# A change to a kernel

A Trainium2 kernel in raw Bass. Each change is traced through the code before it is run; then its result is given, and at the end why.

## The inputs

From the reference program:

~~~python
D_MODEL = 1024
BATCH = 1
SEQ = 512
DEPTH = 2
HEAD_DIM = 64
A_HEADS = 8
B_HEADS = 4
DILATED_CONFIGS = ((128, 1), (512, 4), (2048, 16))
MAX_WINDOW = 2048
Q_BLOCK = 128
A_WIDTH = A_HEADS * HEAD_DIM
B_QK_WIDTH = B_HEADS * 2 * HEAD_DIM
B_V_WIDTH = B_HEADS * 2 * HEAD_DIM
ATTN_IN = 3 * A_WIDTH + 2 * B_QK_WIDTH + B_V_WIDTH
ATTN_OUT = A_WIDTH + B_V_WIDTH
ATTN_SPLITS = (A_WIDTH, 2 * A_WIDTH, 3 * A_WIDTH, 3 * A_WIDTH + B_QK_WIDTH, 3 * A_WIDTH + 2 * B_QK_WIDTH)
LRU_WIDTH = D_MODEL
LRU_BLOCKS = 8
LRU_BLOCK_WIDTH = LRU_WIDTH // LRU_BLOCKS
LRU_C = 8.0
REC_CONV = 4
FFN_DIM = 3 * D_MODEL
FFN_CONV = 3
N_EVEN = (DEPTH + 1) // 2
N_ODD = DEPTH // 2
NORM_EPS = 1e-6
NEG_INF = -1e30
CHUNK = 64
A_HEADS_2 = 4
A_W = A_HEADS_2 * HEAD_DIM
A_LEFT_CHUNKS = 8
A_MAX_REL = 128
B_Q_LORA = 256
B_KV_LORA = 128
B_NOPE = 64
B_ROPE = 32
B_V = 64
ROPE_THETA = 10000.0
C_HEADS = 4
C_W = C_HEADS * HEAD_DIM
FORGET_BIAS_MEAN = 3.0
CONV_CH = 256
CONV_K = 31
N_BRANCH = 4
def setup_inputs(seed=0):
    out = dict(first_inputs(seed))
    for name, value in second_inputs(seed + 1).items():
        if name != "x":
            out[name + "_2"] = value
    return out
def setup_inputs(seed=0):
    import zlib
    import numpy as np
    out = dict(_drawn_inputs(seed))
    spreads = {}
    factors = {'a_q_norm': 8.0,
     'a_k_norm': 8.0,
     'b_q_norm': 3.624,
     'b_k_norm': 3.981,
     'b_sub_norm': 3.399,
     'b_lam_q1': 8.0,
     'rec_norm': 4.439,
     'rec_gate_a_b': 8.0,
     'rec_gate_x_b': 8.0,
     'ffn_conv_b': 4.51,
     'b_gate_2': 8.0,
     'rel_bias_2': 5.346,
     'g_q_lat_2': 8.0,
     'g_kv_lat_2': 8.0,
     'b_dw_2': 4.952,
     'g_conv_ln_2': 9.099,
     'b_conv_ln_2': 26.928,
     'b_forget_2': 34.472,
     'g_ffn_2': 2.755}
    for name, (base, spread) in spreads.items():
        noise = np.random.default_rng([zlib.crc32(name.encode()), seed]).standard_normal(out[name].shape)
        drawn = base * np.exp(spread * noise) if base else spread * noise
        out[name] = __import__('jax').numpy.asarray(drawn.astype(out[name].dtype))
    for name, factor in factors.items():
        out[name] = (out[name] * factor).astype(out[name].dtype)
    return out
~~~

## The kernel

This version passes the check below. Parts that the changes do not touch are left out, as marked.

~~~python
import math
from contextlib import ExitStack
import numpy as np
import concourse.bass as bass
from concourse import mybir
F32 = mybir.dt.float32
F32R = mybir.dt.float32r
I32 = mybir.dt.int32
ALU = mybir.AluOpType
ACT = mybir.ActivationFunctionType
P = 128
S = 512
NB = 4
SLAB = 1024
NSLAB = 470
NRAW = 3
NPAIR = 3
LAG = 2
EPS = 1e-6
BIG = 1e30
# ... lines 21 to 24 left out
    def tick(self, *events, by=1):
        self.n += by
        for event in events:
            self.at[event] = self.n
        return self.sem, by
class Blank:
    def then_inc(self, sem, by):
        pass
    def wait_ge(self, sem, value):
        pass
# ... lines 35 to 41 left out
    def wait_ge(self, signal, event=None):
        value = signal.n if event is None else signal.at[event] if self.counted else signal.at.get(event, 0)
        if self.seen.get(signal, 0) < value:
            self.seen[signal] = value
            self.on.wait_ge(signal.sem, value)
# ... lines 47 to 63 left out
    ident = np.eye(P, dtype=np.float32)
# ... lines 65 to 70 left out
    chunk = np.where((u - 384) // 64 <= p // 64, 0.0, BIG).astype(np.float32)
    rope = np.zeros((P, 4), np.float32)
# ... lines 73 to 78 left out
    common = np.concatenate([ident, blocks, causal, chunk, rope], 1).astype(np.float32)
# ... lines 80 to 88 left out
def program(nc, x_in, small_in, fixed_in, heads_in, rel_in, pos_in, out):
    lay, nsmall = small_layout()
    ctx = ExitStack()
    with ctx:
# ... lines 93 to 96 left out
        def signal(name):
            return Signal(sem(name))
# ... lines 99 to 102 left out
        hT = sb("hT", [P, 8, S])
        xs = sb("xs", [P, 16, S], F32R)
        with nc.sbuf_tensor("att", [P, 32, S], F32) as att:
# ... lines 106 to 108 left out
        raw = sb("raw", [P, NRAW, SLAB])
        w_hi = sb("w_hi", [P, NPAIR, SLAB], F32R)
        w_lo = sb("w_lo", [P, NPAIR, SLAB], F32R)
        pbuf = sb("pbuf", [P, 6, S])
        aug = sb("aug", [P, 2, S])
        btab = sb("btab", [P, 2, S])
        tmp = sb("tmp", [P, 10, S])
        rp = sb("rp", [P, S])
        rt = sb("rt", [P, S])
        ones = sb("ones", [P, 4, P])
        common = sb("common", [P, 1284])
        small = sb("small", [P, nsmall])
        spb = sb("spb", [P, 5, 8])
        hb = sb("hb", [P, 16])
        banks = [ctx.enter_context(nc.psum_tensor(f"ps{i}", [P, S], F32)) for i in range(8)]
        ident = common[:, 0:128]
# ... lines 125 to 128 left out
        one1024, one256, one128, one1 = (ones[:, i, :] for i in range(4))
        eps = tiny[:, 0:1]
# ... lines 131 to 133 left out
        rtok = tiny[:, 10:14]
# ... lines 135 to 138 left out
        def col(name, i=0, p0=0, p1=P):
            at = lay[name][0] + i
            return small[p0:p1, at:at + 1]
# ... lines 142 to 149 stand in the diff
        product = signal("product")
        mean = signal("mean")
        score, turned, mixed = signal("score"), signal("turned"), signal("mixed")
        w_high = signal("w_high")
        high = signal("high")
        squared, rooted = signal("squared"), signal("rooted")
# ... lines 156 to 159 left out
        summed = signal("summed")
        inverse = signal("inverse")
        scaled = signal("scaled")
        least = signal("least")
        weight = signal("weight")
        resid = signal("resid")
        taps = signal("taps")
        vec = signal("vec")
        step = signal("step")
        ready = signal("ready")
        w_low = signal("w_low")
        pool = signal("pool")
# ... lines 172 to 177 stand in the diff
        def put(key, width, spec, group):
            if at_slab["at"] + width > SLAB:
                if at_slab["end"] is not None:
                    closes.add(at_slab["end"])
# ... lines 182 to 188 left out
        def mat(name, layer, c0, kn=8, segs=None, lead=()):
# ... lines 190 to 200 left out
        def attention_steps(stage, units, beside, behind=None):
            n_blocks = NB * units
            steps, later = [], []
            late = None
            for n in range(n_blocks + LAG):
                due, later = later[:1], later[1:]
                if n < n_blocks:
                    steps.append(("score", n))
                if 0 <= n - 1 < n_blocks:
                    steps.append(("weigh", n - 1))
                steps += beside.get(n, [])
                steps += due
                if n >= LAG:
                    steps.append(("turn", n - LAG))
                    if late is not None:
                        steps.append(("mix", late))
# ... lines 217 to 236 left out
        def unit_steps(p):
            return [("qk", (p, i, j)) for i in range(2) for j in range(2)]
        def vb_steps(half):
            return [("vb", (half, i, j)) for i in range(2) for j in range(2)]
        def behind_next(p, after):
            return [[after[0], ("qk_root", p), ("qk_norm", p)], [after[1], ("qk_turn", p)], [after[2]], [after[3]]]
        before0 = unit_steps(0)
        for p in range(2):
            after = unit_steps(p + 1)
            before0 += after[:1] + [("qk_root", p), ("qk_norm", p)] + after[1:] + [("qk_turn", p)]
        after = unit_steps(3)
        parts0 = [[after[0], ("qk_root", 2), ("qk_norm", 2)], [after[1]], [after[2]], [after[3], ("qk_turn", 2)]]
        for p, after in ((3, unit_steps(4)), (4, unit_steps(5)), (5, vb_steps(0))):
            parts0 += behind_next(p, after)
        parts0 += [[f] for f in unit_steps(6)] + behind_next(6, unit_steps(7))
        beside0 = {}
        for i, part in enumerate(parts0):
            beside0.setdefault(0 if i < 2 else i - 1 if i < 6 else i - 2, []).extend(part)
# ... lines 255 to 266 left out
            return pairs.index((n // 4, n % 4 // 2)), n % 2
        forget = ["gather"] + [None] * 5 + ["f0", "f1", "f2", "f3", "f4", "back"] + [None] * 5 + ["sums"]
# ... lines 269 to 277 stand in the diff
        for n, g in enumerate([(0, c) for c in (0, 1, 4, 5, 2, 3, 6, 7)] + [(1, c) for c in range(7)]):
            beside2[12 + n] = [("gated", g)]
        behind2 = {}
        for i, f in enumerate(forget):
            if f:
                behind2.setdefault(4 + i * 8 // len(forget), []).append(("forget", f))
        for i, f in enumerate(tap_list[:50]):
            behind2.setdefault(10 + i * 16 // 50, []).append(f)
        steps2 = before2 + attention_steps("second", 6, beside2, behind2)
        rest = tap_list[50:]
        for i, g in enumerate([(1, 7), (2, 0), (2, 1)]):
            steps2 += rest[4 * i:4 * i + 4] + [("gated", g)]
        for c, what in enumerate(["conv_mean", "conv_var", "conv_norm", "conv_out"]):
            steps2 += [("gated", (2, 2 + c)), (what, 0)]
        steps2 += [("gated", (2, c)) for c in range(6, 8)]
        gate_order = [a for what, a in steps2 if what == "gated"] + [(3, c) for c in range(8)]
        gate_seat = {a: i for i, a in enumerate(gate_order)}
        def first_slot(u):
# ... lines 296 to 305 left out
        def tensor(T):
            pe = T.on
            free = [None] * 8
            ring = {"banks": [5, 6, 7], "i": -1}
# ... lines 310 to 313 left out
            def wait_bank(bank):
                if free[bank] is not None:
                    T.wait_ge(*free[bank])
            def linear(bank, group, specs, rhs, operand, k0=0, k1=None, between=None):
                k1 = len(specs) if k1 is None else k1
                for k in range(k0, k1):
                    key = (group, k)
# ... lines 321 to 323 left out
                    wh = w_hi[:, slab % NPAIR, at:at + P]
# ... lines 325 to 344 left out
            def root(m):
                T.wait_ge(summed, (m, 7))
                T.wait_ge(ready, "ones")
                wait_bank(7)
                sum_over(7, ("root", m), one1024, [tmp[:, 0, :]])
                free[7] = (rooted, ("root", m))
# ... lines 351 to 423 left out
            def token_unit(key, j, bank, c0):
                name, i = key[:-1], key[-1]
                for k in range(8):
                    if (name, k) not in place:
# ... lines 428 to 446 stand in the diff
            def qk(p, i, j):
                kind, half = pairs[p]
# ... lines 449 to 451 left out
            def qk_turn(p):
                for c in range(2):
                    bank = pair_banks[p][c]
                    for b in range(NB):
                        T.wait_ge(scaled, ("qk", p, b // 2))
                        T.wait_ge(l_common, "common")
                        if b == 0:
                            wait_bank(bank)
                        t = pe.transpose(banks[bank][:, P * b:P * b + P],
# ... lines 461 to 466 stand in the diff
            T.wait_ge(vec, "lam_products")
            T.wait_ge(ready, "ones")
            pe.matmul(banks[7][:, 0:2], one1, lp, start=True, stop=True).then_inc(*mean.tick("lam"))
            free[7] = (act, "lam")
            T.wait_ge(summed, (0, 7))
# ... lines 472 to 563 left out
            def rec_out(o, k0, k1):
# ... lines 565 to 574 left out
            for o in range(2, 6):
                rec_out(o, 0, 3)
            for k in range(3, 6):
# ... lines 578 to 584 stand in the diff
            network(1, 3)
            def hybrid(L):
# ... lines 587 to 592 left out
                def c_head(n, c0):
# ... lines 594 to 726 left out
                for part in range(2):
# ... lines 728 to 733 left out
                    for o in range(8):
                        bank = (0, 1, 2, 3)[o % 4]
                        linear(bank, ("down2", L, part, o), mat("w_down_2", L, P * o, 32)[16 * part:16 * part + 16],
                               [hi_lo(hid, k) for k in range(16)],
                               lambda k: T.wait_ge(low, ("hid2", L, 16 * part + k)))
# ... lines 739 to 745 stand in the diff
            def slab_high(n):
                A.wait_ge(l_slab[n % NRAW], n)
                if n >= NPAIR:
                    A.wait_ge(product, ("slab", n - NPAIR))
                ac.activation(w_hi[:, n % NPAIR, :], raw[:, n % NRAW, :], ACT.Copy).then_inc(*w_high.tick(n))
            def weights(group, k0=0):
                for n in opens.get((group, k0), ()):
                    while high_done["n"] < min(n + NPAIR, NSLAB):
                        slab_high(high_done["n"])
                        high_done["n"] += 1
            def unit_weights(group, i):
# ... lines 757 to 772 stand in the diff
                    A.wait_ge(mean, ("square", c - 3) if c > 2 else "tokens")
                    ac.activation(tmp[:, c % 3, :], hT[:, c, :], ACT.Square).then_inc(*squared.tick(("x", m, c)))
                elif c == 0:
                    if m:
                        A.wait_ge(mean, ("root", m - 1) if m > 1 else "tokens")
                    ac.activation(tmp[:, 0, :], hT[:, c, :], ACT.Square).then_inc(*squared.tick(("x", m, c)))
                else:
# ... lines 780 to 785 stand in the diff
                if m > 1:
                    A.wait_ge(inverse, ("root", m - 1))
                ac.activation(tmp[:, 3, :], banks[7][:], ACT.Sqrt, bias=eps, scale=1.0).then_inc(*rooted.tick(("root", m)))
            def copy(dst, src, event, scale=1.0):
                ac.activation(dst, src, ACT.Copy, scale=scale).then_inc(*moved.tick(event))
# ... lines 791 to 799 left out
            def unturn(stage, n, mine):
                i, u = n % NB, n // NB
                for k in mine:
                    A.wait_ge(turned, (stage, n, k))
                    if i == 0 and u:
                        A.wait_ge(mixed, (stage, u - 1))
# ... lines 806 to 821 stand in the diff
                if j == 0:
                    return
                A.wait_ge(product, ("qk", p, i))
                if p:
                    A.wait_ge(summed, ("qk", p - 1, i))
                ac.activation(tmp[:, 4 + i, :], banks[pair_banks[p][i]][:], ACT.Square).then_inc(*squared.tick(("qk", p, i)))
            def qk_root(p):
                A.wait_ge(vec, ("qk_mean", p))
                ac.activation(head_sum[p % 2], head_sum[p % 2], ACT.Sqrt).then_inc(*rooted.tick(("qk", p)))
            def qk_turn(p):
# ... lines 832 to 901 left out
            def network(L, m):
                bc = lay["ffn_conv_b"][0] + 48 * L
                wc = lay["ffn_conv_w"][0] + 144 * L
                for part in range(2):
                    for c in range(12 * part, 12 * part + 12):
                        for half in range(2):
# ... lines 908 to 914 left out
                            ac.activation(tmp[:, 4 + j % 6, :], banks[j % 6][:], ACT.Identity,
                                          bias=small[:, bc + ch:bc + ch + 1],
                                          scale=small[:, wc + 3 * ch + 2:wc + 3 * ch + 3]).then_inc(
                                *act.tick(("up", L, c, half)))
                        g = tmp[:, 4 + 2 * c % 6, :]
                        A.wait_ge(taps, ("up", L, c, 0))
                        ac.activation(g, g, ACT.Gelu_apprx_tanh).then_inc(*act.tick(("gelu", L, c)))
                        A.wait_ge(vec, ("hid", L, c))
                        if part:
                            A.wait_ge(product, ("down", L, 0, 7))
# ... lines 925 to 935 stand in the diff
                        square_chunk(m + 1, 7)
            network(0, 1)
            def rec_gate(c):
                A.wait_ge(scaled, ("rec_g", c))
                ac.activation(att[:, c, :], banks[2 * (c % 2)][:], ACT.Gelu_apprx_tanh).then_inc(*act.tick(("rec_g", c)))
            def rec_in(c):
                A.wait_ge(scaled, ("rec_x", c))
                ac.activation(att[:, 8 + c, :], banks[2 * (c % 2) + 1][:], ACT.Identity, bias=col("rec_conv_b", c),
                              scale=col("rec_conv_w", 4 * c + 3)).then_inc(*act.tick(("rec_x", c)))
# ... lines 945 to 947 left out
            def ring(c):
                return tuple(att[:, 20 + (3 * c + i) % 12, :] for i in range(3))
# ... lines 950 to 958 left out
            def rec_t(c):
                e, t, gi = ring(c)
                A.wait_ge(vec, "softplus")
                A.wait_ge(act, ("rec_a", c))
                ac.activation(t, e, ACT.Tanh, bias=sp8[:, c:c + 1], scale=sp8[:, c:c + 1]).then_inc(*act.tick(("rec_t", c)))
            def rec_2(tiles):
                for c in tiles:
                    e = ring(c)[0]
                    A.wait_ge(act, ("rec_t", c))
# ... lines 968 to 979 stand in the diff
                    root(2)
                rec_2(roots_of.get(c, ()))
                if c >= 5:
                    rec_4(c - 5)
                weights(("rec_x", c))
                if c < 7:
                    rec_gate(c)
                if c:
# ... lines 988 to 1000 stand in the diff
            weights(("rec_a", 7))
            weights(("rec_i", 7))
# ... lines 1003 to 1015 stand in the diff
                    square_chunk(3, o - 1)
            square_chunk(3, 7)
            network(1, 3)
            def hybrid(L):
                m = 4 + 2 * L
                def gated(n, c):
# ... lines 1022 to 1027 left out
                    ac.activation(tmp[:, 6 + i % 2, :], banks[bank_of["gate", L, n, c]][:], ACT.Sigmoid,
                                  bias=col("b_gate", 32 * L + 8 * n + c)).then_inc(*act.tick(("gate", L, n, c)))
# ... lines 1030 to 1032 left out
                for what, a in steps2:
# ... lines 1034 to 1040 left out
                    elif what == "latent_norms":
                        for which in range(2):
                            A.wait_ge(mean, ("latent", L, which))
                            ac.activation(tmp[:, 4 + which, :], banks[bank_of["latent_norm", L, which]][:], ACT.Sqrt,
                                          bias=eps, scale=1.0).then_inc(*rooted.tick(("latent", L, which)))
                    elif what == "latent_parts":
                        for n in ((0, 1), (2,))[a]:
                            A.wait_ge(vec, ("lat", L, n))
# ... lines 1049 to 1054 stand in the diff
                    elif what == "b_key":
                        weights(("b_key", L, a))
                        if a % 2:
                            A.wait_ge(product, ("b_key", L, a))
# ... lines 1059 to 1067 left out
                    elif what == "d_input":
                        c, half = a
                        weights(("d", L, c, half))
                        if half:
# ... lines 1072 to 1078 stand in the diff
                    elif what == "conv_var":
                        for c in range(2):
                            A.wait_ge(vec, ("centred", L, c))
                            ac.activation(tmp[:, 1 + c, :], dcon[:, c, :], ACT.Square).then_inc(*squared.tick(("conv", L, c)))
                    elif what == "conv_norm":
                        A.wait_ge(mean, ("conv_var", L))
                        ac.activation(tmp[:, 4, :], banks[0][:], ACT.Sqrt, bias=eps, scale=1.0).then_inc(
                            *rooted.tick(("conv", L)))
                    elif what == "conv_out":
                        for c in range(2):
                            A.wait_ge(vec, ("normed", L, c))
                            ac.activation(tmp[:, 8 + c, :], dcon[:, c, :], ACT.Silu, bias=col("b_conv_ln", 2 * L + c),
                                          scale=col("g_conv_ln", 2 * L + c)).then_inc(*act.tick(("silu", L, c)))
# ... lines 1092 to 1122 left out
                for part in range(2):
# ... lines 1124 to 1134 left out
                    for o in range(8):
                        weights(("down2", L, part, o))
                        if o and part:
                            square_chunk(m + 1, o - 1)
                    if part:
# ... lines 1140 to 1149 stand in the diff
            ve = V.on
            def chain(t):
                t.then_inc(*step.tick())
            def take_low(pair, src, event):
                V.wait_ge(high, event)
                ve.tensor_tensor(pair[1], src, pair[0].bitcast(F32), ALU.subtract).then_inc(*low.tick(event))
            def chunk(m, c):
# ... lines 1157 to 1163 stand in the diff
                    mine = True
                else:
                    mine = False
                if gname:
# ... lines 1168 to 1174 stand in the diff
                        V.wait_ge(squared, ("x", m, c))
                    if c > 1:
                        V.wait_ge(summed, (m, c - 1))
                    else:
                        V.wait_ge(squared, ("x", m, 0))
                    ve.tensor_tensor(tmp[:, 0, :], tmp[:, 0, :], tmp[:, 1 + c % 2, :], ALU.add).then_inc(
                        *summed.tick((m, c)))
# ... lines 1182 to 1195 left out
            def root(m):
                V.wait_ge(rooted, ("root", m))
                ve.reciprocal(rt[:], tmp[:, 3, :]).then_inc(*inverse.tick(("root", m)))
            def scale(bank, group, m, event):
# ... lines 1200 to 1255 left out
            ve.memset(ones[:, 0, :], 1.0 / 1024)
            ve.memset(ones[:, 1, :], 1.0 / 256)
# ... lines 1258 to 1264 stand in the diff
            ve.tensor_scalar(gqb, col("b_q_norm"), -0.125, None, ALU.mult)
            ve.tensor_scalar(gs, col("b_sub_norm"), 0.8, None, ALU.mult).then_inc(*vec.tick("gains"))
            l0 = lay["lam"][0]
            ve.tensor_tensor(lp[:, 0:1], small[:, l0:l0 + 1], small[:, l0 + 1:l0 + 2], ALU.mult)
            ve.tensor_tensor(lp[:, 1:2], small[:, l0 + 2:l0 + 3], small[:, l0 + 3:l0 + 4], ALU.mult).then_inc(
# ... lines 1270 to 1288 left out
            def qk_norm(p):
# ... lines 1290 to 1413 left out
                ve.tensor_scalar(ang, ang, -3.1415925, None, ALU.max).then_inc(*vec.tick("angles"))
# ... lines 1415 to 1459 left out
            def ring(c):
                return tuple(att[:, 20 + (3 * c + i) % 12, :] for i in range(3))
# ... lines 1462 to 1466 left out
            def rec_3(c):
                e, t, gi = ring(c)
                V.wait_ge(act, ("rec_u", c))
                V.wait_ge(vec, ("rec_g", c))
                ve.tensor_tensor(gi, gi, banks[6 + c % 2][:], ALU.mult).then_inc(*vec.tick(("rec_v", c)))
                chain(ve.scalar_tensor_tensor(out=t, in0=e, scalar=1.0, in1=t, op0=ALU.add, op1=ALU.mult))
                V.wait_ge(vec, ("rec_v", c))
                ve.scalar_tensor_tensor(out=gi, in0=e, scalar=1.0, in1=gi, op0=ALU.add, op1=ALU.mult).then_inc(
                    *vec.tick(("rec_w", c)))
                V.wait_ge(step)
                chain(ve.tensor_scalar(t, t, -1.0, 1.0, ALU.mult, ALU.add))
# ... lines 1478 to 1483 stand in the diff
                if c >= 4:
                    rec_3(c - 4)
                scale(2 * (c % 2), ("rec_g", c), 2, ("rec_g", c))
# ... lines 1487 to 1496 stand in the diff
                m = 4 + 2 * L
                def c_head(n):
                    V.wait_ge(product, ("c_head", L, n))
                    V.wait_ge(inverse, ("root", m))
                    ve.scalar_tensor_tensor(out=att[:, n, :], in0=banks[bank_of["c_head", L, n]][:],
                                            scalar=-0.125 if n % 4 < 2 else 1.0, in1=rt[:], op0=ALU.mult,
                                            op1=ALU.mult).then_inc(*scaled.tick(("c_head", L, n)))
# ... lines 1504 to 1560 left out
                            ve.tensor_copy(att[0:64, 12 + a, :], banks[bank_of["b_key", L, a]][0:64, :]).then_inc(
                                *vec.tick(("b_key", L, a)))
                    elif what == "b_values":
                        V.wait_ge(product, ("b_values", L, 0))
                        ve.tensor_copy(att[:, 20, :], banks[bank_of["b_values", L, 0]][:]).then_inc(*vec.tick(("b_values", L, 0)))
# ... lines 1566 to 1664 left out
                for part in range(2):
                    for c in range(16 * part, 16 * part + 16):
# ... lines 1667 to 1670 left out
                        V.wait_ge(inverse, ("root", m))
                        if c >= 6:
                            V.wait_ge(low, ("hid2", L, c - 6))
                        ve.scalar_tensor_tensor(out=b, in0=banks[c % 6][:], scalar=0.0, in1=rt[:], op0=ALU.max,
                                                op1=ALU.mult).then_inc(*scaled.tick(("up2", L, c)))
                        V.wait_ge(act, ("up2", L, c))
                        take_low(hi_lo(hid, c % 16), b, ("hid2", L, c))
# ... lines 1678 to 1688 stand in the diff
            def slab_low(n):
                G.wait_ge(w_high, n)
                gp.tensor_tensor(w_lo[:, n % NPAIR, :], raw[:, n % NRAW, :], w_hi[:, n % NPAIR, :].bitcast(F32),
                                 ALU.subtract).then_inc(*w_low.tick(n))
            def weights(group, k0=0):
                for n in opens.get((group, k0), ()):
                    while low_done["n"] < min(n + NPAIR, NSLAB):
                        slab_low(low_done["n"])
                        low_done["n"] += 1
# ... lines 1698 to 1701 left out
            def rec_3(c):
                q = tmp[:, 4 + c % 4, :]
                G.wait_ge(vec, ("rec_scan", c))
                G.wait_ge(act, ("rec_g", c))
                gp.tensor_tensor(q, att[:, 8 + c, :], att[:, c, :], ALU.mult).then_inc(*pool.tick(("rec_h", c)))
            def rec_4(c):
                q = tmp[:, 4 + c % 4, :]
# ... lines 1709 to 1714 stand in the diff
                if c >= 5:
                    rec_4(c - 5)
                if c >= 4:
                    rec_3(c - 4)
                weights(("rec_x", c))
                if c:
# ... lines 1721 to 1739 stand in the diff
                for what, a in steps2:
                    if what == "latent":
# ... lines 1742 to 1765 left out
        def sync(Y):
            sy = Y.on
            fetched = {"n": 0}
            def fetch(n):
                if n >= NRAW:
                    Y.wait_ge(w_low, n - NRAW)
                sy.dma_start(raw[:, n % NRAW, :], w_in[n]).then_inc(*l_slab[n % NRAW].tick(n, by=16))
# ... lines 1773 to 1778 left out
            def table(i, src, event, dst):
                sy.dma_start(dst, src).then_inc(*l_table[i].tick(event, by=16))
            last_use = {2: (3, None), 3: (7, None), 4: (11, 0), 5: (11, 1), 6: (15, 0), 7: (15, 1)}
            def first_tables(u):
                for k, i in enumerate(first_slot(u)):
                    if u >= 2:
# ... lines 1785 to 1793 stand in the diff
                    until(("qk", a[0]))
            first_tables(0)
# ... lines 1796 to 1804 left out
            for L in range(2):
# ... lines 1806 to 1814 left out
                for what, a in steps2:
# ... lines 1816 to 1830 left out
                    elif what == "forget":
# ... lines 1832 to 1842 left out
                        elif a == "sums":
                            Y.wait_ge(vec, ("sums", L))
                            Y.wait_ge(vec, ("aug", L))
                            for h in range(4):
                                p0 = 64 * (h % 2) + 32 * (h // 2)
                                sy.dma_start(aug[p0:p0 + 1, 0, :], tmp[h:h + 1, 5, :]).then_inc(*l_aug.tick(by=16))
                                sy.dma_start(aug[p0 + 1:p0 + 2, 1, :], tmp[h:h + 1, 4, :]).then_inc(*l_aug.tick(L, by=16))
            while fetched["n"] < NSLAB:
                fetch(fetched["n"])
# ... lines 1852 to 1858 stand in the diff
        for engine in (tensor, scalar, vector, gpsimd, sync):
            engine(Engine(Blank(), False))
# ... lines 1861 to 1878 left out
def kernel(**inputs):
# ... lines 1880 to 1882 left out
    lay, nsmall = small_layout()
    small = np.zeros((P, nsmall), np.float32)
# ... lines 1885 to 1907 left out
    common, heads = fixed_tables()
# ... lines 1909 to 1916 left out
    weights = np.zeros((NSLAB, P, SLAB), np.float32)
# ... lines 1918 to 1930 left out
~~~

## The check

Each version is built for the chip and then run in the instruction-level simulator with its race detector on. The run must end, and the outputs must be finite and agree with the reference within bounds. A version can fail by a data race, a semaphore race, a deadlock, NaN or inf, wrong values, a read of memory that it has not written, or a refusal by the build. The simulator fills memory that was never written with NaN and refuses most reads of bytes that still belong to an earlier tile. The race detector takes semaphore waits and drains, with what follows from them, as order. Queue order serves between TensorE's matmuls and transposes, except in the row-tile case below; on another engine it does not order a compute instruction's write after an earlier compute instruction's read, whatever the distance. It also counts as data races, when nothing orders them, two engines on one PSUM bank and 32-partition quadrant, reads included; two matmuls from different row tiles of one tiling mode into one bank and quadrant; and two Pool instructions in which different Q7 cores both read or both write the same 16 partitions, the cores being counted from each operand's start partition. A wait on an engine's compute instruction covers its earlier compute instructions. Most reads of SBUF or PSUM bytes last written under another tensor's name are refused, padding included.

## Change 1, to the kernel above

~~~diff
--- before.py
+++ after.py
@@ -142,8 +142,8 @@
         def tcol(i):
             return tiny[:, 16 + i % 192:17 + i % 192]
         l_slab = [signal(f"l_slab{i}") for i in range(NRAW)]
-        l_x = [signal(f"l_x{q}") for q in range(4)]
-        l_small, l_common, l_pos = signal("l_small"), signal("l_common"), signal("l_pos")
+        l_x = [signal(f"l_x{q}") for q in range(5)]
+        l_gain, l_small, l_common, l_pos = signal("l_gain"), signal("l_small"), signal("l_common"), signal("l_pos")
         l_table = [signal(f"l_table{i}") for i in range(4)]
         l_hop, l_aug = signal("l_hop"), signal("l_aug")
         l_out = [signal(f"l_out{c}") for c in range(8)]
@@ -172,6 +172,8 @@
         def hi_lo(buf, k):
             return buf[:, 2 * k, :], buf[:, 2 * k + 1, :]
         xr = [hi_lo(xs, k) for k in range(8)]
+        x_parts = [(0, 1), (1, 2), (2, 4), (4, 6), (6, 8)]
+        x_part = [0, 1, 2, 2, 3, 3, 4, 4]
         pieces, place, opens, closes = [], {}, {}, set()
         bank_of = {}
         at_slab = {"n": -1, "at": SLAB, "end": None}
@@ -269,9 +271,9 @@
         tap_list = [("tap", (c, n)) for n in range(31) for c in range(2)]
         c_heads = {0: 0, 1: P, 2: 2 * P, 3: 3 * P, 4: 1184, 6: 1440, 5: 1312, 7: 1568}
         before2 = [("latent", 0), ("by_token", 0), ("latent", 1), ("latent", 2), ("c_head", 0), ("latent_norms", 0),
-                   ("ahead", 1), ("latent_parts", 1), ("ahead", 2), ("latent_parts", 0), ("ahead", 3), ("c_head", 1),
-                   ("c_head", 2), ("c_head", 3)]
-        beside2 = {0: [("rope", 0)], 1: [("b_key", 0), ("b_key", 1)], 2: [("c_head", 4), ("b_values", 0)],
+                   ("ahead", 1), ("latent_parts", 1), ("ahead", "rope"), ("latent_parts", 0), ("ahead", 2),
+                   ("c_head", 1), ("rope", 0), ("c_head", 2), ("c_head", 3)]
+        beside2 = {0: [("b_key", 0), ("b_key", 1), ("rope_keys", 0)], 1: [("c_head", 4)], 2: [("b_values", 0)],
                    3: [("b_query", 0), ("b_query", 1)], 4: [("d_input", (0, 0))], 5: [("d_input", (0, 1))], 6: [("c_head", 6)],
                    7: [("b_key", 2), ("b_key", 3), ("b_query", 2)], 8: [("b_query", 3), ("d_input", (1, 0))],
                    9: [("d_input", (1, 1))], 10: [("c_head", 5)], 11: [("c_head", 7)]}
@@ -428,19 +430,20 @@
                         put((name, k), 256, ("attn_w_in", (0,), P * k, [(c0, c0 + 256)]), (name, 0))
                 if j == 0:
                     wait_bank(bank)
-                o = banks[bank][:, 256 * j:256 * j + 256]
-                cols = slice(P * (2 * i + j), P * (2 * i + j) + P)
-                for k in range(8):
+                for k in range(4 * j, 4 * j + 4):
                     slab, at = place[name, k]
                     wh, wl = w_hi[:, slab % NPAIR, at:at + 256], w_lo[:, slab % NPAIR, at:at + 256]
                     rh, rl = xr[k]
                     T.wait_ge(w_low, slab)
                     T.wait_ge(low, ("x", 0, k))
-                    pe.matmul(o, rh[:, cols], wh, start=(k == 0), stop=False)
-                    pe.matmul(o, rl[:, cols], wh, start=False, stop=False)
-                    last = pe.matmul(o, rh[:, cols], wl, start=False, stop=(k == 7))
-                    done = [key] if j and k == 7 else []
-                    if i and j and (name, k) in closes:
+                    for b in range(2):
+                        o = banks[bank][:, 256 * b:256 * b + 256]
+                        cols = slice(P * (2 * i + b), P * (2 * i + b) + P)
+                        pe.matmul(o, rh[:, cols], wh, start=(k == 0 and b == 0), stop=False, skip_group_check=(b > 0))
+                        pe.matmul(o, rl[:, cols], wh, start=False, stop=False, skip_group_check=(b > 0))
+                        last = pe.matmul(o, rh[:, cols], wl, start=False, stop=(k == 7), skip_group_check=(b > 0))
+                    done = [key] if k == 7 else []
+                    if i and (name, k) in closes:
                         done.append(("slab", slab))
                     if done:
                         last.then_inc(*product.tick(*done))
@@ -461,6 +464,9 @@
                                          tmp[:, 6 + b // 2, 256 * (b % 2) + P * c:256 * (b % 2) + P * c + P], ident)
                     t.then_inc(*turned.tick(("qk", p, c)))
                     free[bank] = (vec if c else moved, ("qk", p, c))
+            T.wait_ge(ready, "ones")
+            for i in range(12):
+                pe.matmul(banks[7][:, 0:P], one1, one1024, start=True, stop=True)
             values("va", mat("attn_w_in", 0, 0, segs=[(1024, 1536)]), xr, 0, 0)
             for b in range(NB):
                 free[b] = (moved if b % 2 else vec, ("va", b))
@@ -578,7 +584,7 @@
                 for o in range(6):
                     rec_out(o, k, k + 1)
             for c in (6, 7):
-                free[c] = (vec, ("rec_v", c))
+                free[c] = (vec, ("rec_scan", c))
             for o in range(8):
                 rec_out(o, 6 if o < 6 else 0, 8)
                 free[o] = (resid, ("rec", o))
@@ -739,7 +745,21 @@
                         free[bank] = (resid, ("down2", L, part, o))
             for L in range(2):
                 hybrid(L)
-            root(8)
+            T.wait_ge(summed, (8, 6))
+            wait_bank(7)
+            for b in range(NB):
+                pe.matmul(banks[7][:, b:b + 1], tmp[:, 0, P * b:P * b + P], one1024[:, 0:1], start=(b == 0), stop=True,
+                          skip_group_check=(b > 0))
+            T.wait_ge(squared, ("x", 8, 7))
+            for b in range(NB):
+                t = pe.matmul(banks[7][:, b:b + 1], tmp[:, 2, P * b:P * b + P], one1024[:, 0:1], start=False, stop=True,
+                              skip_group_check=True)
+            t.then_inc(*mean.tick(("root", 8)))
+            wait_bank(6)
+            for b in range(NB):
+                T.wait_ge(vec, ("final_diag", b))
+                t = pe.matmul(banks[6][:, P * b:P * b + P], one1, tmp[:, 3, P * b:P * b + P], start=True, stop=True)
+            t.then_inc(*mean.tick("final"))
         def scalar(A):
             ac = A.on
             high_done = {"n": 0}
@@ -757,16 +777,12 @@
                 while high_done["n"] < opens[group, 0][i] + NPAIR:
                     slab_high(high_done["n"])
                     high_done["n"] += 1
-            def square_chunk(m, c):
+            def gain_high(m, c):
                 gname, g0 = gains[m]
-                if m == 0:
-                    A.wait_ge(l_x[c // 2], "x")
-                    A.wait_ge(l_small, "small")
-                else:
-                    A.wait_ge(resid, ("chunk", m, c))
                 if gname:
                     ac.activation(xr[c][0], hT[:, c, :], ACT.Identity, scale=col(gname, g0 + c)).then_inc(
                         *high.tick(("x", m, c)))
+            def square(m, c):
                 if m == 0 and c % 2:
                     return
                 if m == 1:
@@ -780,6 +796,10 @@
                     if c > 2:
                         A.wait_ge(summed, (m, c - 2))
                     ac.activation(tmp[:, 1 + c % 2, :], hT[:, c, :], ACT.Square).then_inc(*squared.tick(("x", m, c)))
+            def square_chunk(m, c):
+                A.wait_ge(resid, ("chunk", m, c))
+                gain_high(m, c)
+                square(m, c)
             def root(m):
                 A.wait_ge(mean, ("root", m))
                 A.wait_ge(ready, "ones")
@@ -806,16 +826,15 @@
                     copy(pt[:, k, 0:i + 1, P * i:P * i + P],
                          banks[turn_bank(stage, n, k)][:, 0:P * (i + 1)].rearrange("p (j c) -> p j c", c=P),
                          ("turned", stage, n, k))
-            ac.dma_start(small[:], small_in).then_inc(*l_small.tick("small", by=16))
-            for q in range(4):
-                ac.dma_start(hT[:, 2 * q:2 * q + 2, :], x_in[:, 2 * q:2 * q + 2, :]).then_inc(*l_x[q].tick("x", by=16))
-            ac.dma_start(common[:], fixed_in).then_inc(*l_common.tick("common", by=16))
-            ac.dma_start(rp[64:128, :].bitcast(I32), pos_in.broadcast_to([64, S])).then_inc(*l_pos.tick("pos", by=16))
+            ac.dma_start(small[:, 0:8], small_in[:, 0:8]).then_inc(*l_gain.tick("gain", by=16))
             for c in range(8):
+                A.wait_ge(l_x[x_part[c]], "x")
+                A.wait_ge(l_gain, "gain")
+                gain_high(0, c)
                 if c % 2 == 0 and c // 2 < NPAIR:
                     slab_high(c // 2)
                     high_done["n"] += 1
-                square_chunk(0, c)
+                square(0, c)
             def qk(p, i, j):
                 if i == j:
                     unit_weights(("qk", p), i)
@@ -925,11 +944,11 @@
                         take_high(hi_lo(hid, c % 12)[0], g, ("hid", L, c))
                     if L == 0 and part == 0:
                         softplus()
-                    if L == 1 and part == 0:
-                        A.wait_ge(vec, "angles")
-                        ac.activation(rp[64:128, :], pbuf[64:128, 0, :], ACT.Sin).then_inc(*act.tick("rope"))
                     for o in range(8):
                         weights(("down", L, part, o))
+                        if L == 1 and part == 0 and o == 3:
+                            A.wait_ge(vec, "angles")
+                            ac.activation(rp[64:128, :], pbuf[64:128, 0, :], ACT.Sin).then_inc(*act.tick("rope"))
                         if o and part:
                             square_chunk(m + 1, o - 1)
                     if part:
@@ -968,12 +987,16 @@
                     ac.activation(e, e, ACT.Exp, bias=s1[:, c:c + 1], scale=s1[:, c:c + 1]).then_inc(*act.tick(("rec_e", c)))
                 for c in tiles:
                     if c >= 2:
-                        A.wait_ge(vec, ("rec_v", c - 2))
+                        A.wait_ge(vec, ("rec_v" if c < 6 else "rec_scan", c - 2))
                     ac.activation(banks[6 + c % 2][:], ring(c)[1], ACT.Sqrt, scale=0.25).then_inc(*act.tick(("rec_u", c)))
             def rec_4(c):
                 A.wait_ge(pool, ("rec_h", c))
                 take_high(hid[:, c, :], tmp[:, 4 + c % 4, :], ("rec_y", c))
             roots_of = {3: (0, 1), 5: (2, 3), 7: (4, 5)}
+            def rec_decay(c):
+                t = ring(c)[1]
+                A.wait_ge(vec, ("rec_1e", c))
+                ac.activation(t, t, ACT.Identity, bias=ones[:, 3, 0:1], scale=-1.0).then_inc(*act.tick(("rec_decay", c)))
             for c in range(8):
                 weights(("rec_g", c))
                 if c == 0:
@@ -988,13 +1011,15 @@
                     weights(("rec_a", c - 1))
                     weights(("rec_i", c - 1))
                 rec_in(c)
+                if c == 7:
+                    rec_gate(7)
                 if c:
                     rec_1(c - 1)
                 if 0 < c < 7:
                     rec_t(c - 1)
                 rec_high(c)
             rec_t(6)
-            rec_gate(7)
+            rec_decay(4)
             rec_4(3)
             for o in range(2):
                 weights(("rec_out", o))
@@ -1003,13 +1028,20 @@
             rec_1(7)
             rec_t(7)
             rec_2((6, 7))
+            rec_decay(6)
+            rec_4(4)
             for o in range(2, 6):
                 weights(("rec_out", o))
-            for k in range(3, 6):
-                rec_4(k + 1)
-                for o in range(6):
-                    weights(("rec_out", o), k)
+            rec_4(5)
+            rec_decay(7)
+            for o in range(6):
+                weights(("rec_out", o), 3)
+            rec_4(6)
+            for o in range(6):
+                weights(("rec_out", o), 4)
             rec_4(7)
+            for o in range(6):
+                weights(("rec_out", o), 5)
             for o in range(8):
                 weights(("rec_out", o), 6 if o < 6 else 0)
                 if o:
@@ -1049,6 +1081,7 @@
                             take_high(lat[n][0], att[:, 8 + n, :], ("lat", L, n))
                     elif what == "rope":
                         weights(("rope", L))
+                    elif what == "rope_keys":
                         A.wait_ge(vec, ("rope_key", L, 0))
                         for h in range(1, 4):
                             copy(att[64:96, 12 + h, :], att[64:96, 12, :], ("rope_key", L, h))
@@ -1072,7 +1105,9 @@
                             A.wait_ge(scaled, ("d", L, c))
                             ac.activation(tmp[:, 8 + c, :], banks[bank_of["d", L, c, 1]][:], ACT.Tanh, scale=0.5).then_inc(
                                 *act.tick(("d", L, c)))
-                    elif what in ("c_head", "ahead"):
+                    elif what == "ahead":
+                        weights(("rope", L) if a == "rope" else ("c_head", L, a))
+                    elif what == "c_head":
                         weights(("c_head", L, a))
                     elif what == "gated":
                         gated(*a)
@@ -1140,10 +1175,11 @@
                         square_chunk(m + 1, 7)
             for L in range(2):
                 hybrid(L)
-            root(8)
+            A.wait_ge(mean, ("root", 8))
+            ac.activation(rtok, banks[7][:, 0:NB], ACT.Sqrt, bias=eps, scale=1.0).then_inc(*rooted.tick(("root", 8)))
             for c in range(8):
                 A.wait_ge(vec, ("final", c))
-                ac.dma_start(out[:, c, :], tmp[:, 1 + c, :]).then_inc(*l_out[c].tick("out", by=16))
+                ac.dma_start(out[:, c, :], tmp[:, (1, 2, 4, 5, 6, 7, 8, 9)[c], :]).then_inc(*l_out[c].tick("out", by=16))
             for c in range(8):
                 A.wait_ge(l_out[c], "out")
         def vector(V):
@@ -1157,7 +1193,7 @@
                 gname, g0 = gains[m]
                 hi, lo = xr[c]
                 if m == 0 and c % 2:
-                    V.wait_ge(l_x[c // 2], "x")
+                    V.wait_ge(l_x[x_part[c]], "x")
                     if c > 2:
                         V.wait_ge(summed, (m, c - 2))
                     chain(ve.tensor_tensor(tmp[:, 1 + c % 2, :], hT[:, c, :], hT[:, c, :], ALU.mult))
@@ -1168,7 +1204,7 @@
                     V.wait_ge(high, ("x", m, c))
                     ve.scalar_tensor_tensor(out=lo, in0=hT[:, c, :], scalar=col(gname, g0 + c), in1=hi.bitcast(F32),
                                             op0=ALU.mult, op1=ALU.subtract).then_inc(*low.tick(("x", m, c)))
-                if c and m != 1:
+                if c and m != 1 and (m, c) != (8, 7):
                     if mine:
                         V.wait_ge(step)
                     else:
@@ -1258,7 +1294,10 @@
             ve.memset(ones[:, 2, :], 1.0 / 128)
             ve.memset(ones[:, 3, :], 1.0)
             ve.memset(tiny[:, 0:1], EPS).then_inc(*ready.tick("ones"))
-            for c in range(8):
+            chunk(0, 0)
+            V.wait_ge(w_high, 0)
+            ve.tensor_tensor(w_lo[:, 0, :], raw[:, 0, :], w_hi[:, 0, :].bitcast(F32), ALU.subtract).then_inc(*w_low.tick(0))
+            for c in range(1, 8):
                 chunk(0, c)
             V.wait_ge(l_small, "small")
             ve.tensor_scalar(gq, col("a_q_norm"), -0.125, None, ALU.mult)
@@ -1478,6 +1517,26 @@
                 V.wait_ge(vec, ("rec_w", c))
                 V.wait_ge(step)
                 ve.tensor_tensor_scan(att[:, 8 + c, :], t, gi, 0.0, ALU.mult, ALU.add).then_inc(*vec.tick(("rec_scan", c)))
+            def rec_last(c):
+                e, t, gi = ring(c)
+                u = banks[6 + c % 2][:]
+                V.wait_ge(act, ("rec_e", c))
+                ve.scalar_tensor_tensor(out=t, in0=e, scalar=1.0, in1=t, op0=ALU.add, op1=ALU.mult).then_inc(
+                    *vec.tick(("rec_1e", c)))
+                V.wait_ge(act, ("rec_u", c))
+                V.wait_ge(vec, ("rec_g", c))
+                ve.tensor_tensor(u, gi, u, ALU.mult).then_inc(*vec.tick(("rec_v", c)))
+                V.wait_ge(vec, ("rec_v", c))
+                ve.scalar_tensor_tensor(out=u, in0=e, scalar=1.0, in1=u, op0=ALU.add, op1=ALU.mult).then_inc(
+                    *vec.tick(("rec_w", c)))
+                if c == 5:
+                    V.wait_ge(vec, ("rec_1e", c))
+                    ve.tensor_scalar(t, t, -1.0, 1.0, ALU.mult, ALU.add).then_inc(*vec.tick(("rec_decay", c)))
+                    V.wait_ge(vec, ("rec_decay", c))
+                else:
+                    V.wait_ge(act, ("rec_decay", c))
+                V.wait_ge(vec, ("rec_w", c))
+                ve.tensor_tensor_scan(att[:, 8 + c, :], t, u, 0.0, ALU.mult, ALU.add).then_inc(*vec.tick(("rec_scan", c)))
             for c in range(8):
                 if c == 0:
                     root(2)
@@ -1487,10 +1546,10 @@
                 rec_0(c)
                 if 0 < c < 7:
                     rec_1(c - 1)
-            rec_3(4)
+            rec_last(4)
             rec_1(7)
             for c in range(5, 8):
-                rec_3(c)
+                rec_last(c)
             residuals(range(8), ("rec_out",), 3, ("rec",))
             network(1, 3)
             def hybrid(L):
@@ -1678,11 +1737,17 @@
                     residuals((0, 1, 2, 3) * 2, ("down2", L, part), m + 1 if part else None)
             for L in range(2):
                 hybrid(L)
-            root(8)
-            V.wait_ge(inverse, ("root", 8))
+            V.wait_ge(rooted, ("root", 8))
+            chain(ve.reciprocal(rtok, rtok))
+            V.wait_ge(step)
+            V.wait_ge(inverse, ("root", 7))
+            for b in range(NB):
+                ve.tensor_scalar(tmp[:, 3, P * b:P * b + P], ident, rtok[:, b:b + 1], None, ALU.mult).then_inc(
+                    *vec.tick(("final_diag", b)))
+            V.wait_ge(mean, "final")
             for c in range(8):
-                ve.scalar_tensor_tensor(out=tmp[:, 1 + c, :], in0=hT[:, c, :], scalar=col("g_final", c), in1=rt[:],
-                                        op0=ALU.mult, op1=ALU.mult).then_inc(*vec.tick(("final", c)))
+                ve.scalar_tensor_tensor(out=tmp[:, (1, 2, 4, 5, 6, 7, 8, 9)[c], :], in0=hT[:, c, :], scalar=col("g_final", c),
+                                        in1=banks[6][:], op0=ALU.mult, op1=ALU.mult).then_inc(*vec.tick(("final", c)))
         def gpsimd(G):
             gp = G.on
             low_done = {"n": 0}
@@ -1709,6 +1774,8 @@
                 G.wait_ge(high, ("rec_y", c))
                 gp.tensor_tensor(hid[:, 8 + c, :], q, hid[:, c, :].bitcast(F32), ALU.subtract).then_inc(
                     *pool.tick(("rec_y", c)))
+            G.wait_ge(w_low, 0)
+            low_done["n"] += 1
             through(("rec_g", 0))
             for c in range(8):
                 weights(("rec_g", c))
@@ -1721,19 +1788,26 @@
                     weights(("rec_a", c - 1))
                     weights(("rec_i", c - 1))
             rec_4(3)
+            rec_3(4)
             for o in range(2):
                 weights(("rec_out", o))
             weights(("rec_a", 7))
             weights(("rec_i", 7))
-            rec_3(4)
+            rec_4(4)
+            rec_3(5)
             for o in range(2, 6):
                 weights(("rec_out", o))
-            for k in range(3, 6):
-                rec_4(k + 1)
-                rec_3(k + 2)
-                for o in range(6):
-                    weights(("rec_out", o), k)
+            rec_4(5)
+            rec_3(6)
+            for o in range(6):
+                weights(("rec_out", o), 3)
+            rec_4(6)
+            rec_3(7)
+            for o in range(6):
+                weights(("rec_out", o), 4)
             rec_4(7)
+            for o in range(6):
+                weights(("rec_out", o), 5)
             for L in range(2):
                 through(("va2", L))
                 weights(("va2", L))
@@ -1785,9 +1859,14 @@
                         n, lane = last_use[u]
                         Y.wait_ge(least, ("first", n, k if lane is None else lane))
                     table(i, heads_in[2 * u + k if u < 4 else 4 + u], ("first", u), tslots[i])
-            for n in range(NRAW):
-                fetch(n)
-                fetched["n"] += 1
+            for q, (c0, c1) in enumerate(x_parts):
+                sy.dma_start(hT[:, c0:c1, :], x_in[:, c0:c1, :]).then_inc(*l_x[q].tick("x", by=16))
+                if q % 2 == 0:
+                    fetch(fetched["n"])
+                    fetched["n"] += 1
+            sy.dma_start(small[:, 8:nsmall], small_in[:, 8:nsmall]).then_inc(*l_small.tick("small", by=16))
+            sy.dma_start(common[:], fixed_in).then_inc(*l_common.tick("common", by=16))
+            sy.dma_start(rp[64:128, :].bitcast(I32), pos_in.broadcast_to([64, S])).then_inc(*l_pos.tick("pos", by=16))
             until("va")
             for what, a in before0:
                 if what == "qk":
@@ -1852,7 +1931,7 @@
                 fetched["n"] += 1
         tensor(Engine(Blank(), False))
         every = [product, mean, score, turned, mixed, w_high, high, squared, rooted, risen, act, moved, low, summed, inverse,
-                 scaled, least, weight, resid, taps, vec, step, ready, w_low, pool, l_small, l_common, l_pos, l_hop, l_aug]
+                 scaled, least, weight, resid, taps, vec, step, ready, w_low, pool, l_gain, l_small, l_common, l_pos, l_hop, l_aug]
         every += l_slab + l_x + l_table + l_out
         for s in every:
             s.n, s.at = 0, {}
~~~

### Trace

1. The diff, in order.
- Signals: `l_x` grows from 4 to 5 entries and `l_gain` is new. `x_parts`/`x_part` split the eight chunks of `hT` into five DMAs.
- `before2`/`beside2`: "rope" moves ahead of `c_head` 2. "rope_keys" and `("ahead", "rope")` are new, and `c_head` 4 moves from 2 to 1.
- `token_unit`: `j` now selects half of k, and both token blocks are done per k in one bank.
- Twelve warm-up matmuls go into `banks[7][:, 0:P]`.
- `free[6]` and `free[7]` wait for `rec_scan` instead of `rec_v`.
- The final norm is done per token through banks 7 and 6 and `tmp[:, 3]`.
- ACT: `square_chunk` is split, the loads move to the sync queue, Sin moves to `o == 3`, `rec_decay` is added, and the `rec_4` and `weights` calls are reordered.
- V: slab 0's low half, `rec_last` for tiles 4 to 7, and the new tail.
- Pool: `low_done` starts past slab 0, and the `rec_3`/`rec_4` calls move ahead among the `weights` calls.

2. Loads. `x_part = [0,1,2,2,3,3,4,4]` agrees with the ranges (0,1),(1,2),(2,4),(4,6),(6,8). `fetch` runs at q = 0, 2, 4, which is three slabs, equal to NRAW. ACT waits for `l_x[x_part[c]]` and `l_gain` before `gain_high(0, c)`. V's odd squares wait for `l_x[x_part[c]]`. Does ACT lose its `l_small` wait? V waits for `l_small` before "gains", and later ACT waits on `vec` (`("qk_mean", p)`) carry that order. The layout that puts the first gain in columns 0 to 7 is left out.

3. Slab 0. V waits for `w_high` 0, writes `w_lo[:, 0, :]` and ticks `w_low` to 1. Pool has `G.wait_ge(w_low, 0)` before its own first increment, so the two incrementers are ordered. ACT does `gain_high(0,0)`, then `slab_high(0)`, and V's `chunk(0,0)` needs only the former. Slab 3's overwrite of slot 0 goes through `product ("slab", 0)`, which follows PE's `w_low` wait. This closes.

4. `token_unit`. For i=0, j=0, k runs 0..3. The only `start=True` is at k=0, b=0, which clears the written bits of the whole bank. The b=1 matmul at k=0 then finds clear bits and overwrites, as the Trainium skill's PSUM page says of disjoint columns in a bank. At j=1, k=4..7 adds to both halves and k=7 ticks the key. On i=1, j=0, k=3 ticks slab A, which j=1 does not read. ACT at (1,1) asks for slab B+2, which needs slab A's product, and (1,0) now supplies it. No cycle.

5. Warm-up matmuls. `one1` and `one1024` are covered by `T.wait_ge(ready, "ones")`. Bank 7 is next used by PE itself at "lam" with `start=True`. This closes.

6. Recurrence, normal form. ACT's `rec_2` issues `rec_e` for both tiles, then per tile `ac.activation(banks[6 + c % 2][:], ring(c)[1], ACT.Sqrt, scale=0.25)` as `rec_u`. So `rec_u` reads `t = ring(c)[1]`. In `rec_3`, V does `V.wait_ge(act, ("rec_u", c))` before it overwrites t. In `rec_last` the first lines are `V.wait_ge(act, ("rec_e", c))` and then `out=t, in0=e, scalar=1.0, in1=t`. The `rec_u` wait comes only after that. Is `rec_u`'s read of t ordered before V's write of t by something else?

7. Tile 4. In the c=7 trip ACT runs `rec_2((4,5))` before `rec_in(7)`. V's `rec_0(7)` stands before `rec_last(4)`. Its body is left out, but if it waits for `("rec_x", 7)`, that count covers `rec_u` 4 and 5. Tiles 4 and 5 are plausibly safe.

8. Tile 6. ACT's order after the loop is `rec_t(6)`, `rec_decay(4)`, `rec_4(3)`, `rec_1(7)`, `rec_t(7)`, then `rec_2((6, 7))`: `rec_e` 6, `rec_e` 7, `rec_u` 6 (waits `rec_scan` 4), `rec_u` 7 (waits `rec_scan` 5), then `rec_decay(6)`. If `rec_e` 6 makes `act` equal N, `rec_u` 6 is N+2.
V's order is `rec_last(4)`, `rec_1(7)`, `rec_last(5)`, `rec_last(6)`. The last waits for N only, then writes t of tile 6. `rec_last(5)`'s waits on `act` are `rec_e` 5 and `rec_u` 5, both below N; its decay is made on V. `rec_1(7)` is left out, but ACT's matching tile-7 steps, `rec_1(7)` and `rec_t(7)`, come before `rec_2((6, 7))`, hence below N as well.
The first V wait at N+2 or above is `V.wait_ge(act, ("rec_u", c))`, one instruction after the write. ACT's wait for `rec_scan` 4 orders V before ACT, the wrong direction. So ACT's read of `ring(6)[1]` and V's write of the same 512 columns on all 128 partitions are unordered.

9. Would the values also break? `rec_u` 6 can start once `rec_scan` 4 lands and ACT gets there, while V still has all of tile 5 to do. The read may well come first in time, so values may be right, but timing is not order. If V came first, the Sqrt would read `(1+e)*t`, finite but wrong.

10. Tile 7. `rec_last(6)` waits for `("rec_decay", 6)`, issued after `rec_u` 7, so tile 7's write is ordered. Only tile 6 is left exposed. Cycles: `rec_decay(6)` waits for `rec_1e` 6, which V issues before it waits for the decay. No hang there.

11. Bank reuse. `rec_u` 6 into bank 6 waits for `rec_scan` 4, and `rec_u` 7 into bank 7 waits for `rec_scan` 5. PE's `free` now waits for `rec_scan` 6 and 7. Each V instruction has one PSUM tensor input (`u`) and fp32 output. This closes.

12. Second stage. "ahead" with "rope" calls `weights(("rope", L))` on ACT before PE's rope. ACT's `rope_keys` waits for `("rope_key", L, 0)`. V's and Pool's branches are left out. Sin at `o == 3` still follows "angles".

13. Tail. Squares 0..6 are in `tmp[:, 0]` and square 7 is in `tmp[:, 2]`, since 1 + 7 % 2 = 2. Bank 7's first column write uses `start=True` and the other columns overwrite clear bits. V waits for `rooted` 8, makes the reciprocal, scales `ident` into `tmp[:, 3]`, and PE waits for each `final_diag`. Output slots 1 and 2 are written after `mean "final"`, past PE's reads. This closes.

14. Weighing. The finding is step 8: on tile 6, V rewrites `t` behind a wait for `rec_e` only, while ACT's `rec_u` still has to read it. The missing order holds on every schedule, so the race detector should report it. Nothing met earlier in the printed lines fails. The forecast is a data race in SBUF between ACT's read and V's write.

Verdict before the run: it fails with a data race (chance of passing: 7 in 100).

### Result

The version failed with a data race.

~~~text
RaceCondition: Single-core race (core 0)
WRITE(att) without proper synchronization with prior op READ(att) which is Activation instruction #489, but this WRITE is only synchronized with Activation instructions through #487.
Prior Instruction I-2175 : ACT Activation wait:S[vec]>=96 out=[dt.float32@ps6_set:[[512, 128], [1, 512]]] in=[dt.float32@att_set+13824:[[16384, 128], [1, 512]], 0, 0.25, 0] func=ActivationFunctionType.Sqrt  update:S[act]++1
Current Instruction I-6150 : DVE TensorScalarPtr wait:S[act]>=128 out=[dt.float32@att_set+13824:[[16384, 128], [1, 512]]] in=[dt.float32@att_set+13312:[[16384, 128], [1, 512]], 1, dt.float32@att_set+13824:[[16384, 128], [1, 512]]] op0=AluOpType.add reverse0=False op1=AluOpType.mult reverse1=False apply_transpose=False is_tensor_scalar_addr=False is_scalar_tensor_tensor=True is_tensor_tensor_scan=False negate_second_output=False  update:S[vec]++1
~~~

## Trying a fix

Step 8 holds: columns 13824 are slot 27, `t` of tile 6. The ACT read #489 is `rec_u` 6; DVE's `act>=128` reaches only #487, `rec_e` 6. The first write of `rec_last` must wait for `rec_u`, which covers `rec_e` and protects all four tiles.

~~~diff
--- before.py
+++ after.py
@@ -1521,8 +1521,7 @@
                 e, t, gi = ring(c)
                 u = banks[6 + c % 2][:]
-                V.wait_ge(act, ("rec_e", c))
+                V.wait_ge(act, ("rec_u", c))
                 ve.scalar_tensor_tensor(out=t, in0=e, scalar=1.0, in1=t, op0=ALU.add, op1=ALU.mult).then_inc(
                     *vec.tick(("rec_1e", c)))
-                V.wait_ge(act, ("rec_u", c))
                 V.wait_ge(vec, ("rec_g", c))
                 ve.tensor_tensor(u, gi, u, ALU.mult).then_inc(*vec.tick(("rec_v", c)))
~~~

The write of `t` now follows the Sqrt that reads it, and `rec_e` comes earlier on ACT. No cycle arises: `rec_u` 6 and 7 need only `rec_scan` 4 and 5, while each `rec_decay` comes after its tile's `rec_u` and waits for a `rec_1e` that V can then issue. No count changes. The remaining risk is a second fault hidden behind this one, in the second stage's left-out branches or in the new tail. Chance of passing: 80 in 100.

The patched version passed the check.

The run confirms that the race is gone and that none of the check's other faults follows; the patched version was not run on a chip. The patch cures the fault. It rules out the overlap of `rec_1e` with the Sqrt of the same tile, which on tile 6 was the race itself. Placing `rec_1e` after the `rec_v` product, behind the `rec_u` wait where it stood, would also serve; no run tested that.

## Why change 1 failed

The rule comes from the message and the check: a write must be ordered after the other engine's earlier read, by waits or drains and what follows from them. Before the change `rec_3` waited for `rec_u` before overwriting `t`.

A chip would be exposed too, since the Trainium skill's architecture page calls unsynced access to the same memory a real hazard: V may write `t` while ACT still runs `rec_e` 7, so the Sqrt would take `(1+e)*t` (not run).

The trace in hindsight. The forecast was right, by the real cause, and step 8 decided it.

Step 11 is false in "Each V instruction has one PSUM tensor input": `rec_1e` and the `c == 5` decay read only `att`; three instructions of `rec_last` read `u`. Step 1 is false in "the loads move to the sync queue": `small[:, 0:8]` is still loaded by `ac.dma_start`.

Steps 2, 7, 8 and 12 leaned on left-out lines: the gain layout, `rec_0(7)`, `rec_1(7)`, and V's and Pool's branches. The message names tile 6, in line with step 7's "plausibly safe" for tiles 4 and 5. Tile 5 needs no left-out line: `rec_last(4)` waits for `rec_decay` 4, which ACT issues after `rec_u` 5. What protected tile 4 is not printed. The patched version passed, so the check found no second fault behind this one.

To carry over. When a rewritten sequence moves a write ahead of a wait it used to follow, check that the waits still before it, with what follows from them, cover every earlier read of that buffer by another engine. Count the instructions that engine issues in between, as where it handles tiles in pairs.
